# A change to a kernel

A Trainium2 kernel in raw Bass. Each change is traced through the code before it is run; then its result is given, and at the end why.

## The inputs

From the reference program:

~~~python
D_MODEL = 2048
BATCH = 1
SEQ = 256
DEPTH = 1
DEC_BATCH = 8
DEC_SEQ = 4
PAST_LEN = 2048
PAGE_SIZE = 128
CONV_WIDTH = D_MODEL // 2
CONV_K = 3
POOL_WIDTH = D_MODEL // 2
POOL_WINDOWS = (2, 4, 8, 16)
N_POOL_GROUPS = 4
POOL_GROUP = POOL_WIDTH // N_POOL_GROUPS
POOL_STATE = 15
CHUNK = 128
GMLP_WIDTH = D_MODEL // 2
GMLP_HEAD = 128
GMLP_HEADS = GMLP_WIDTH // GMLP_HEAD
N_BRANCH = 3
IN_COLS = 3 * CONV_WIDTH + POOL_WIDTH + 2 * GMLP_WIDTH + N_BRANCH * D_MODEL
N_GROUPS_MOE = 4
EXP_PER_GROUP = 4
N_EXPERTS = N_GROUPS_MOE * EXP_PER_GROUP
TOP_K = 2
D_FF_EXPERT = D_MODEL // 4
EPS = 1e-6
kernel_name = 'hybrid_conv_pool_gmlp_hmoe_step'
_drawn_inputs = setup_inputs
def setup_inputs(seed: int = 0) -> dict:
    key = jax.random.key(seed)
    ks = jax.random.split(key, 32)
    f32 = jnp.float32
    def nrm(k, shape, scale=1.0):
        return jax.random.normal(k, shape, f32) * scale
    D = D_MODEL
    return {
        'x_prompt': nrm(ks[0], (BATCH, SEQ, D)),
        'x_sample': nrm(ks[1], (DEC_BATCH, DEC_SEQ, D)),
        'c_prompt': nrm(ks[2], (BATCH, D)),
        'c_sample': nrm(ks[3], (DEC_BATCH, D)),
        'state_conv': nrm(ks[4], (DEPTH, DEC_BATCH, CONV_K - 1, CONV_WIDTH)),
        'state_pool': nrm(ks[5], (DEPTH, DEC_BATCH, POOL_STATE, POOL_WIDTH)),
        'w_ada': nrm(ks[6], (DEPTH, D, 6 * D), 0.2 * D ** -0.5),
        'b_ada': nrm(ks[7], (DEPTH, 6 * D), 0.01),
        'g_norm1': 1.0 + nrm(ks[8], (DEPTH, D), 0.05),
        'w_in': nrm(ks[9], (DEPTH, D, IN_COLS), D ** -0.5),
        'conv_w': nrm(ks[10], (DEPTH, CONV_K, CONV_WIDTH), CONV_K ** -0.5),
        'pool_w': nrm(ks[11], (DEPTH, N_POOL_GROUPS, POOL_GROUP, POOL_GROUP), POOL_GROUP ** -0.5),
        'pool_scale': 1.0 + nrm(ks[12], (DEPTH, POOL_WIDTH), 0.1),
        'g_v': 1.0 + nrm(ks[13], (DEPTH, GMLP_WIDTH), 0.05),
        'w_s': nrm(ks[14], (DEPTH, GMLP_HEADS, CHUNK, CHUNK), CHUNK ** -0.5),
        'b_s': 1.0 + nrm(ks[15], (DEPTH, GMLP_HEADS, CHUNK), 0.1),
        'w_br': nrm(ks[16], (DEPTH, N_BRANCH, CONV_WIDTH, D), CONV_WIDTH ** -0.5),
        'w_o': nrm(ks[17], (DEPTH, D, D), D ** -0.5),
        'g_norm2': 1.0 + nrm(ks[18], (DEPTH, D), 0.05),
        'w_rg': nrm(ks[19], (DEPTH, D, N_GROUPS_MOE), D ** -0.5),
        'b_rg': nrm(ks[20], (DEPTH, N_GROUPS_MOE), 0.01),
        'w_re': nrm(ks[21], (DEPTH, D, N_EXPERTS), D ** -0.5),
        'b_re': nrm(ks[22], (DEPTH, N_EXPERTS), 0.01),
        'w_gate': nrm(ks[23], (DEPTH, N_EXPERTS, D, D_FF_EXPERT), D ** -0.5),
        'w_up': nrm(ks[24], (DEPTH, N_EXPERTS, D, D_FF_EXPERT), D ** -0.5),
        'w_down': nrm(ks[25], (DEPTH, N_EXPERTS, D_FF_EXPERT, D), D_FF_EXPERT ** -0.5),
        'g_final': 1.0 + nrm(ks[26], (D,), 0.05),
    }
def setup_inputs(seed=0):
    import zlib
    import numpy as np
    out = dict(_drawn_inputs(seed))
    spreads = {}
    factors = {'b_ada': 2.971,
     'pool_scale': 4.403,
     'b_s': 4.389,
     'g_norm2': 4.323,
     'b_rg': 8.0,
     'b_re': 8.0}
    for name, (base, spread) in spreads.items():
        noise = np.random.default_rng([zlib.crc32(name.encode()), seed]).standard_normal(out[name].shape)
        drawn = base * np.exp(spread * noise) if base else spread * noise
        out[name] = __import__('jax').numpy.asarray(drawn.astype(out[name].dtype))
    for name, factor in factors.items():
        out[name] = (out[name] * factor).astype(out[name].dtype)
    return out
~~~

## The kernel

This version passes the check below. Parts that the changes do not touch are left out, as marked.

~~~python
from contextlib import ExitStack
import concourse.bass as bass
from concourse import mybir
from concourse.bass import ds
F32 = mybir.dt.float32
F32R = mybir.dt.float32r
I32 = mybir.dt.int32
ALU = mybir.AluOpType
ACT = mybir.ActivationFunctionType
AX_X = mybir.AxisListType.X
P = 128
D = 2048
KT = D // P
TP = 256
NB, NL = 8, 4
TS = NB * NL
T = TP + TS
TT = [(0, P), (P, P), (TP, TS)]
NSEQ = 1 + NB
W = D // 2
WT = W // P
NPAR = 4
PST = 15
HALF = 8
NSPL = 3
NE, EPG, NG = 16, 4, 4
NR = NG + NE
# ... lines 28 to 34 stand in the diff
SQ_BEFORE = 5
ADA1_BLOCKS = 8
ADA_CHUNKS = 4
MIX_TILES = 48
MIX_RING = 6
# ... lines 40 to 47 left out
SH1, SC1, GT1, SH2, SC2, GT2 = (KT * i for i in range(6))
class Tally:
    def __init__(self, eng, sem):
        self.eng, self.sem, self.n, self.at = eng, sem, 0, None
# ... lines 52 to 56 left out
    def link(self, ins):
        ins.then_inc(self.sem, 1)
        self.after()
    def after(self):
        if self.at is None:
            self.n += 1
            self.eng.wait_ge(self.sem, self.n)
        else:
            self.k += 1
            self.eng.wait_ge(self.sem, self.reg * self.per + (self.at + self.k))
def build(nc, x_in, c_in, conv_in, pool_in, par_in, inv_in, w_ada, w_mix, w_gt, w_br, w_o, pool_w, w_s, b_s,
          w_r, b_r, w_gate, w_up, w_down, y_out, conv_out, pool_out, v_out):
    ctx = ExitStack()
    with ctx:
# ... lines 71 to 73 left out
        def size(shape):
            n = 4
            for s in shape[1:]:
                n *= s
            return n
        def region(off, end, *parts):
            out = []
            for name, shape, dt in parts:
                out.append(at(name, off, shape, dt))
                off += (size(shape) + 31) // 32 * 32
            assert off <= end, (parts[0][0], off, end)
            return out
        UNITS = [(t_, q) for q in range(4) for t_ in range(3)]
        BANK_OF = (2, 3, 4, 5, 6, 7, 4, 5, 6, 7, 2, 3)
# ... lines 88 to 90 left out
        o_h = o_s + 2 * NSPL * HALF * P * 4 + 2 * KB
        o_y = o_h + 2 * KT * T * 4
        o_p = o_y + 3 * KT * T * 4
        o_end = 229344 - base
# ... lines 95 to 98 left out
        dring = [at(f"dring{k}", 8 * KB * k, [P, D]) for k in range(12)]
        wst, = region(48 * KB, 52 * KB, ("wst", [P, WT, P], F32))
        merged, = region(o_m, o_s, ("merged", [P, KT, T], F32))
        o_x = o_m
        zzs, cst, ctmp, pp, pa, pb_, pps0, pps1, pst0, pst1 = region(
# ... lines 104 to 109 left out
        vsq, = region(o_x, o_x + 12 * KB, ("vsq", [P, WT, T], F32))
        vtok, = region(o_x, o_x + 12 * KB, ("vtok", [P, 3, W], F32))
        bd, bs = region(o_x + 12 * KB, o_s, ("bd", [TS, WT, TS], F32), ("bs", [P, WT, P], F32))
        wh, wl = region(o_s, o_h, ("wh", [P, NSPL, HALF, P], F32R), ("wl", [P, NSPL, HALF, P], F32R))
        hh, hl = region(o_h, o_y, ("hh", [P, KT, T], F32R), ("hl", [P, KT, T], F32R))
        mh, ml = region(o_h, o_y, ("mh", [P, KT, T], F32R), ("ml", [P, KT, T], F32R))
        proj, = region(o_y, o_p, ("proj", [P, MIX_TILES, T], F32))
        ysp, = region(o_y, o_p, ("ysp", [P, MIX_TILES, T], F32R))
# ... lines 118 to 131 stand in the diff
            ("w4", [P, 4], F32), ("br", [P, NR], F32), ("valid", [P, 3], F32), ("lg", [P, 3, NR], F32),
# ... lines 133 to 139 stand in the diff
        a1, a2, v_var, v_rs, v_t = region(
            o_q2, o_end, ("a1", [P, KT, NSEQ], F32), ("a2", [P, KT, NSEQ], F32), ("v_var", [P, T], F32),
            ("v_rs", [P, T], F32), ("v_t", [P, T], F32))
# ... lines 143 to 150 stand in the diff
            return tlo_a[0:TS, f0:f0 + n] if f0 < TLO_A else tlo_b[0:TS, f0 - TLO_A:f0 - TLO_A + n]
        print('FREE', o_end - o_q)
        bank = [ctx.enter_context(nc.psum_tensor(f"bank{k}", [P, 512], F32)) for k in range(8)]
        def sem(name):
            return ctx.enter_context(nc.semaphore(name))
        x_loaded, c_loaded, par_loaded, mixpar_loaded, x1_loaded = (
            sem(n) for n in ("x_loaded", "c_loaded", "par_loaded", "mixpar_loaded", "x1_loaded"))
        slot_loaded = [sem(f"slot_loaded{k}") for k in range(12)]
        mix_loaded = [sem(f"mix_loaded{k}") for k in range(MIX_RING)]
        br_loaded = sem("br_loaded")
        ada_loaded = [sem("ada_loaded0"), sem("ada_loaded1")]
        pps_loaded = [sem("pps_loaded0"), sem("pps_loaded1")]
        stores = sem("stores")
        pst_stored = [sem("pst_stored0"), sem("pst_stored1")]
        v_stored, conv_stored = sem("v_stored"), sem("conv_stored")
        w_used = sem("w_used")
        ada_used = sem("ada_used")
        ada_sel = sem("ada_sel")
        sums_done, pool_mm, vtr_done, mix_mm = (sem(n) for n in ("sums_done", "pool_mm", "vtr_done", "mix_mm"))
        logit_sums, logits_done, htr_done, rank_done = (sem(n) for n in ("logit_sums", "logits_done", "htr_done", "rank_done"))
        gath_done, tr_done, st_done, scat_done, moe_used = (
            sem(n) for n in ("gath_done", "tr_done", "st_done", "scat_done", "moe_used"))
        sq_ready, std_ready, part_ready, hh_ready, hi_ready = (
            sem(n) for n in ("sq_ready", "std_ready", "part_ready", "hh_ready", "hi_ready"))
        hp_ready = sem("hp_ready")
# ... lines 176 to 190 stand in the diff
        def mix_unit(it, k):
            if k >= 2 * MIX_RING:
                it, k = it + 1, k - 2 * MIX_RING
            s, h = k // 2, k % 2
            return (mixw[s][:, HALF * h:HALF * (h + 1), :], mix_loaded[s], it * 16 + 16, it * (2 * MIX_RING) + k, k % NSPL)
# ... lines 196 to 205 left out
                v, k = v + 1, k - 6
            s, h = k // 2, k % 2
            return (mixw[s][:, HALF * h:HALF * (h + 1), :], mix_loaded[s], v * 16 + 16 * (MIX_IT + KT + 1),
                    v * 6 + (WO_BASE + k), k % NSPL)
        def mix_then_gates(it, k):
# ... lines 211 to 217 stand in the diff
        @block.sync
        def _(sp):
            sp.dma_start(xa[:], x_in).then_inc(x_loaded, 16)
            sp.dma_start(cT[:], c_in).then_inc(c_loaded, 16)
            sp.dma_start(par[:], par_in).then_inc(par_loaded, 16)
# ... lines 223 to 229 left out
            with sp.Fori(0, 3) as it:
                for k in range(8):
                    sp.wait_ge(ada_used, it * 8 + (k + 1))
                    sp.dma_start(ring8[k][:], ada_src(ds(it + (1 + 4 * (k // 4)), 1), k % 4))\
# ... lines 234 to 249 left out
            with sp.Fori(1, MIX_IT) as it:
                for k in range(MIX_RING):
                    sp.wait_ge(lo_ready, it * 12 + (2 * k + 2 - 12))
                    sp.dma_start(mixw[k][:], w_mix[ds(it * MIX_RING + k, 1)].rearrange("a p k c -> p (a k) c"))\
                        .then_inc(mix_loaded[k], 16)
            def gate_load(ot, n, at_value):
                sp.wait_ge(lo_ready, at_value)
                sp.dma_start(mixw[n][:], w_gt[ds(ot * 3 + n, 1)].rearrange("a p k c -> p (a k) c"))\
                    .then_inc(mix_loaded[n], 16)
            def br_load(ot):
                sp.wait_ge(lo_ready, ot * GATE_HALVES + MIX_HALVES)
                sp.dma_start(brw[:], w_br[ds(ot, 1)].rearrange("a p k c -> p (a k) c")).then_inc(br_loaded, 16)
            def ada_load(ot, j):
                sp.wait_ge(ada_used, ot * 4 + (32 + j - 1))
                sp.dma_start(adaw[j % 2][:], ada_src(ds(ot + ADA1_BLOCKS, 1), j))\
# ... lines 265 to 301 left out
            sp.wait_ge(merged_ready, KT + 1)
# ... lines 303 to 314 left out
            with sp.Fori(1, NE) as n:
                for c in range(12):
                    sp.wait_ge(moe_used, n * 12 + (c + 1 - 12))
                    expert_load(n, c)
            sp.wait_ge(rounds_ready, 1)
            rounds = sp.value_load(rnd[0:1, 0:1], min_val=1, max_val=-(-T // CAP))
            with sp.If(rounds > 1):
                with sp.Fori(1, rounds) as r:
                    with sp.Fori(0, NE) as n:
                        for c in range(12):
                            sp.wait_ge(moe_used, r * (12 * NE) + n * 12 + (c + 1 - 12))
                            expert_load(n, c)
            for q in range(4):
                sp.wait_ge(y_ready, q + 1)
# ... lines 329 to 336 left out
        def _(gp):
# ... lines 338 to 357 left out
            select(bd[:], [[0, WT], [1, TS]], 0, -1, ALU.is_ge, 0.0).then_inc(masked, 1)
# ... lines 359 to 364 left out
            for f in range(WT):
# ... lines 366 to 383 left out
                gp.tensor_tensor(yl, bg, yh.bitcast(F32), ALU.subtract).then_inc(ya_ready, 1)
# ... lines 385 to 411 left out
                chain.link(gp.tensor_tensor(p_t[:, 0:TP], mean[:, 16:NPP], pp[:, 16:NPP], ALU.subtract))
                gp.tensor_tensor(p_s, mean_s[:, :, 16:20], ps_[:, :, 16:20], ALU.subtract).then_inc(d_ready, 1)
# ... lines 414 to 419 left out
            for f in range(WT):
# ... lines 421 to 424 left out
                gp.tensor_tensor(ysp[:, 4 * f + 2, :], proj[:, 4 * f + 2, :],
                                 ysp[:, 4 * f + 3, :].bitcast(F32), ALU.subtract).then_inc(ybs_ready, 1)
            gp.wait_ge(v_stored, 16)
            gp.wait_ge(vtr_done, 6)
            for f in range(WT):
# ... lines 430 to 432 left out
                gp.tensor_tensor(ysp[:, 5 * WT + f, :], proj[:, 5 * WT + f, :],
                                 ysp[:, 4 * WT + f, :].bitcast(F32), ALU.subtract).then_inc(ycs_ready, 1)
            gp.wait_ge(ada_sel, ADA1_BLOCKS + KT + 1)
# ... lines 436 to 443 left out
            gp.tensor_tensor(hs, hs, v_rs[:, TP:T].unsqueeze(1).broadcast_to([P, KT, TS]), ALU.mult)\
                .then_inc(hs_ready, 1)
            hs4 = hs.rearrange("p f (b l) -> p f b l", l=NL)
            gp.wait_ge(hs_ready, 1)
            gp.tensor_tensor(hs4, hs4, mod[:, SH2:SH2 + KT, 1:NSEQ].unsqueeze(3).broadcast_to([P, KT, NB, NL]),
                             ALU.add).then_inc(hs_ready, 1)
# ... lines 450 to 466 stand in the diff
            for f in range(3, KT, 4):
                chain.link(gp.tensor_scalar(h2[:, f, :], x1[:, f, :], par[:, C_GF + f:C_GF + f + 1], 0.0, ALU.mult, ALU.add))
            gp.wait_ge(rs_ready, 2)
            for f in range(3, KT, 4):
                gp.tensor_tensor(h2[:, f, :], h2[:, f, :], v_rs[:], ALU.mult).then_inc(yp_ready, 1)
        @block.scalar
        def _(act):
            act.sem_inc(tile_saved, MIX_RING)
            act.sem_inc(sig_ready, 3)
            for s in from_one["scalar"]:
                act.sem_inc(s, 1)
            def split_hi(unit):
# ... lines 479 to 481 left out
                act.activation(wh[:, b], src, ACT.Copy).then_inc(hi_ready, 1)
# ... lines 483 to 485 left out
            def save_part(n):
                act.wait_ge(ada_used, n * 4 + 4)
                act.wait_ge(ada_sel, n + 1)
                act.activation(part[:], bank[6][:], ACT.Copy).then_inc(part_ready, 1)
# ... lines 490 to 499 left out
            for q in range(4):
# ... lines 501 to 504 left out
                act.activation(hh[:, 4 * q:4 * q + 4, :], xa[:, 4 * q:4 * q + 4, :], ACT.Copy).then_inc(hh_ready, 1)
            for k in range(NSPL):
                split_hi(mix_unit(0, k))
            def mix_step(it, s, unit):
                split_hi(unit(it, 2 * s + 3))
                act.wait_ge(w_used, it * 12 + (2 * s + 2 + NSPL))
                act.activation(proj[:, ds(it * MIX_RING + s, 1), :].rearrange("p a t -> p (a t)"),
                               bank[s][:, 0:T], ACT.Copy).then_inc(tile_saved, 1)
# ... lines 513 to 516 left out
            def save_vtok(u):
                tt, half_ = u // 2, u % 2
                n = TT[tt][1]
# ... lines 520 to 522 left out
            for s in range(MIX_RING):
                mix_step(MIX_IT - 1, s, mix_then_gates)
                if s == 0:
                    for f in range(WT):
                        act.wait_ge(pool_mm, f + 1)
                        act.activation(proj[:, 4 * f + 2, :], bank[6 + f % 2][:, 0:T], ACT.Copy,
# ... lines 529 to 538 left out
            def merged_heads(q):
                act.wait_ge(merged_ready, 4 * q + 4 + 1)
                act.activation(mh[:, 4 * q:4 * q + 4, :], merged[:, 4 * q:4 * q + 4, :], ACT.Copy).then_inc(mh_ready, 1)
            def gates_step(ot, unit):
                for n in range(3):
                    split_hi(unit(ot, 2 * n + 3))
                    act.wait_ge(w_used, ot * GATE_HALVES + (MIX_HALVES + 2 * n + 2 + NSPL))
                    act.wait_ge(merged_ready, ot + 1)
# ... lines 547 to 563 left out
            for f in range(KT):
                act.wait_ge(h_ready, 4 + f + 1)
                act.activation(h2[:, f, 0:TP], h2[:, f, 0:TP], ACT.Identity, bias=mod[:, SH2 + f, 0:1])\
                    .then_inc(hp_ready, 1)
            act.wait_ge(logit_sums, 1)
            act.activation(lgp[:], bank[1][:, 0:T], ACT.Copy).then_inc(lgp_ready, 1)
            def take(u):
                t_, q = UNITS[u]
                n = TT[t_][1]
                act.wait_ge(htr_done, u + 1)
                b = bank[BANK_OF[u]]
                if u not in BY_GPSIMD:
                    last = act.activation(thi[0:n, t_, 512 * q:512 * q + 512], b[0:n, :], ACT.Copy)
                else:
# ... lines 578 to 584 stand in the diff
            act.wait_ge(exp_in, 1)
            act.activation(sc[:, :, 31:36], sc[:, :, 26:31], ACT.Exp).then_inc(exp_ready, 1)
            for u in range(8, 12):
                take(u)
            def experts(i):
                for q in range(4):
                    act.wait_ge(gath_done, i * 8 + (2 * q + 1) + 1)
                    act.activation(xg[:, 4 * q:4 * q + 2, :],
                                   bank[4].rearrange("p (a n) -> p a n", a=2) if q % 2 == 0 else
                                   bank[6].rearrange("p (a n) -> p a n", a=2), ACT.Copy).then_inc(xg_a, 1)
                for e in range(EPG):
                    m1 = i * EPG + (e + 1)
                    act.wait_ge(moe_used, m1 * 12 - 4)
                    act.wait_ge(tr_done, i * EPG + e + 1)
                    act.activation(gus[:], bank[0][:], ACT.Copy).then_inc(gu_saved, 1)
                    act.wait_ge(st_done, m1 + 1)
                    act.activation(sT[e % 2][:], bank[0][:, 0:T], ACT.Copy).then_inc(st_ready, 1)
                    act.wait_ge(tr_done, m1 + 1)
                    act.wait_ge(hid_ready, i * EPG + e + 1)
# ... lines 604 to 610 stand in the diff
                with act.Fori(0, NG) as g:
                    experts(r * NG + g)
            for j in range(8):
                act.wait_ge(acc_ready, rounds * (8 * NE) + (j + 2))
                for f in (j, 8 + j):
# ... lines 616 to 618 left out
        def _(dve):
            chain = Tally(dve, dch)
            dve.sem_inc(x1_ready, 3)
            for s in from_one["vector"]:
                dve.sem_inc(s, 1)
            def tt(out, a, b, op):
                return dve.tensor_tensor(out, a, b, op)
            def split_lo(unit):
                src, _, _, u, b = unit
                dve.wait_ge(hi_ready, u + 1)
                tt(wl[:, b], src, wh[:, b].bitcast(F32), ALU.subtract).then_inc(lo_ready, 1)
# ... lines 630 to 638 left out
            def seqs(ap):
                return ap[:, 1:NSEQ].unsqueeze(2).broadcast_to([P, NB, NL])
            def save_mod(n, chunk):
                dve.wait_ge(ada_sel, n + 1 + 1)
                bias = par[:, ds(chunk, 4)].unsqueeze(2).broadcast_to([P, 4, NSEQ])
                tt(mod[:, ds(chunk, 4), :], bank[7][:, 0:4 * NSEQ].rearrange("p (c s) -> p c s", s=NSEQ), bias, ALU.add)\
                    .then_inc(mod_ready, 1)
            def scales(a, first, g, k0, n):
                chain.link(dve.scalar_tensor_tensor(
                    a[:, k0:k0 + n, :], mod[:, first + k0:first + k0 + n, :], 1.0,
                    par[:, g + k0:g + k0 + n].unsqueeze(2).broadcast_to([P, n, NSEQ]), ALU.add, ALU.mult))
            def modulate(x, a, shift, q):
                sl = slice(4 * q, 4 * q + 4)
                def seqs4(ap):
                    return ap[:, :, 1:NSEQ].unsqueeze(3).broadcast_to([P, 4, NB, NL])
# ... lines 654 to 659 left out
            rsqrt(bank[0][:, 0:T], D, 1)
            chain.link(tt(xa[:], xa[:], v_rs[:].unsqueeze(1).broadcast_to([P, KT, T]), ALU.mult))
            dve.wait_ge(par_loaded, 48)
            for q in range(4):
                save_mod(2 * q, SH1 + 4 * q)
                save_mod(2 * q + 1, SC1 + 4 * q)
                dve.wait_ge(mod_ready, 2 * q + 3)
# ... lines 667 to 670 left out
                tt(hl[:, sl, :], xa[:, sl, :], hh[:, sl, :].bitcast(F32), ALU.subtract).then_inc(hl_ready, 1)
# ... lines 672 to 700 left out
            def merged_rests(q):
                dve.wait_ge(mh_ready, q + 1)
                sl = slice(4 * q, 4 * q + 4)
                tt(ml[:, sl, :], merged[:, sl, :], mh[:, sl, :].bitcast(F32), ALU.subtract).then_inc(ml_ready, 1)
            def gates_step(ot, unit):
# ... lines 706 to 724 left out
                tt(dst, dst, gt[:, 0, :], ALU.add).then_inc(merged_ready, 1)
# ... lines 726 to 731 left out
            def save_x1(v, s):
                o1 = ds(v * 3 + s, 1)
                gate1 = mod[:, ds(v * 3 + (GT1 + s), 1), :].rearrange("p a s -> p (a s)")
# ... lines 735 to 738 left out
                chain.link(tt(smp(v_t[:, 0:TS]), smp(bank[s][:, TP:T]), seqs(gate1), ALU.mult))
                tt(dst[:, TP:T], dst[:, TP:T], v_t[:, 0:TS], ALU.add).then_inc(x1_ready, 1)
# ... lines 741 to 756 left out
            chain.link(tt(h2[:, :, TP:T].rearrange("p f (b l) -> p f b l", l=NL),
                          x1[:, :, TP:T].rearrange("p f (b l) -> p f b l", l=NL),
                          a2[:, :, 1:NSEQ].unsqueeze(3).broadcast_to([P, KT, NB, NL]), ALU.mult))
            dve.wait_ge(sums_done, 3)
            rsqrt(bank[2][:, 0:T], D, 3)
            dve.sem_inc(rs_ready, 1)
            for f in range(KT):
                dve.scalar_tensor_tensor(h2[:, f, 0:TP], x1[:, f, 0:TP], a2[:, f, 0:1], v_rs[:, 0:TP], ALU.mult,
                                         ALU.mult).then_inc(h_ready, 1)
            def rest(u):
# ... lines 767 to 778 stand in the diff
            for t_, (_, n) in enumerate(TT):
                last = tt(lg[0:n, t_, :], bank[0][0:n, 32 * t_:32 * t_ + NR], br[0:n, :], ALU.add)
            chain.link(last)
            def col(a, n=1):
                return sc[:, :, a:a + n]
            def wide(ap, n):
                return ap.broadcast_to([P, 3, n])
            def reduce(out, src, op):
                chain.link(dve.tensor_reduce(out, src, AX_X, op))
            def top_of(src, m, eq, one, w):
                reduce(col(m), src, ALU.max)
                chain.link(tt(col(eq, 4), src, wide(col(m), 4), ALU.is_equal))
                chain.link(tt(col(eq, 4), col(eq, 4), w4[:].unsqueeze(1).broadcast_to([P, 3, 4]), ALU.mult))
# ... lines 792 to 795 left out
            chain.link(tt(col(26, 4), lg[:, :, 0:4], wide(col(G_MAX), 4), ALU.subtract))
            by_group = mk[:].rearrange("p t (g j) -> p t g j", g=NG)
            def spread(dst, four):
                dve_ = dst.rearrange("p t (g j) -> p t g j", g=NG)
                return tt(dve_, col(OHG, 4).unsqueeze(3).broadcast_to([P, 3, NG, EPG]),
                          four.unsqueeze(2).broadcast_to([P, 3, NG, EPG]), ALU.mult)
            chain.link(tt(by_group, lg[:, :, 4:20].rearrange("p t (g j) -> p t g j", g=NG),
                          col(OHG, 4).unsqueeze(3).broadcast_to([P, 3, NG, EPG]), ALU.mult))
# ... lines 804 to 807 left out
            tt(col(30), col(M2), col(M1), ALU.subtract).then_inc(exp_in, 1)
# ... lines 809 to 820 left out
            chain.link(tt(col(OHG, 4), col(OHG, 4), valid[:].unsqueeze(2).broadcast_to([P, 3, 4]), ALU.mult))
            spread(mk[:], col(OH1, 4)).then_inc(mk_ready, 1)
# ... lines 823 to 825 left out
            chain.link(dve.scalar_tensor_tensor(rk[:, :, 0:NE], bank[1][:, 0:3 * NE].rearrange("p (t e) -> p t e", e=NE),
                                                1.0, mk[:], ALU.add, ALU.mult))
            chain.link(dve.tensor_scalar(rk[:, :, 0:NE], rk[:, :, 0:NE], -1.0, None, ALU.add))
            dve.tensor_scalar(rk[:, :, NE:NE + EPG], rk[:, :, 0:EPG], -float(CAP), None, ALU.add)
            def one_hot(four):
                tt(oh[:].rearrange("p t (e c) -> p t e c", e=EPG),
                   iota[:].unsqueeze(1).unsqueeze(1).broadcast_to([P, 3, EPG, CAP]),
                   rk[:, :, four].unsqueeze(3).broadcast_to([P, 3, EPG, CAP]), ALU.is_equal).then_inc(oh_ready, 1)
            one_hot(slice(0, EPG))
            chain.link(dve.tensor_reduce(sc[:, 0, 8:8 + NE], bank[1][:, 64:64 + 3 * NE].rearrange(
                "p (t e) -> p e t", e=NE), AX_X, ALU.add))
            dve.tensor_scalar(sc[:, 0, 1:6], iota[:, 0:5], float(CAP), None, ALU.mult)
            chain.link(dve.tensor_reduce(sc[:, 0, 0:1], sc[:, 0, 8:8 + NE], AX_X, ALU.max))
            chain.link(tt(sc[:, 0, 1:6], sc[:, 0, 0:1].broadcast_to([P, 5]), sc[:, 0, 1:6], ALU.is_gt))
            chain.link(dve.tensor_reduce(sc[:, 0, 6:7], sc[:, 0, 1:6], AX_X, ALU.add))
            dve.tensor_copy(rnd[:, 0:1], sc[:, 0, 6:7]).then_inc(rounds_ready, 1)
            for u in range(8, 12):
                rest(u)
            def save_scat(j, total):
                dve.wait_ge(scat_done, total + (j + 1))
                b = 4 + 2 * (j % 2)
                for h in range(2):
                    last = tt(smp(scaled[:, j % 2, h, :]), smp(bank[b + h][:, TP:T]), seqs(mod[:, GT2 + 8 * h + j, :]), ALU.mult)
# ... lines 849 to 854 left out
                tt(x1[:].rearrange("p (h j) t -> p h j t", h=2)[:, :, j, TP:T],
                   x1[:].rearrange("p (h j) t -> p h j t", h=2)[:, :, j, TP:T], scaled[:, j % 2], ALU.add).then_inc(acc_ready, 1)
            def experts(i, g):
                chain.loop(i, 8 * EPG)
                four = ds(g * EPG, EPG)
                dve.wait_ge(oh_ready, i + 1)
                dve.wait_ge(st_done, i * EPG + 1)
                tt(gc[:], oh[:].bitcast(F32).rearrange("p t (e c) -> p t e c", e=EPG),
                   cb[:, :, four].unsqueeze(3).broadcast_to([P, 3, EPG, CAP]), ALU.mult).then_inc(gc_ready, 1)
                for q in range(4):
# ... lines 865 to 884 stand in the diff
                with dve.Fori(0, NG) as g:
                    experts(r * NG + g, g)
                dve.tensor_scalar(rk[:], rk[:], -float(CAP), None, ALU.add).then_inc(round_ready, 1)
                dve.wait_ge(round_ready, r + 1)
            chain.loop(rounds, 8 * EPG * NG)
            for j in range(8):
                save_scat(j, rounds * (8 * NE))
            dve.wait_ge(sums_done, 4)
            rsqrt(bank[0][:, 0:T], D, 4)
            dve.sem_inc(rs_ready, 1)
            for q in range(4):
# ... lines 896 to 898 left out
                last.then_inc(y_ready, 1)
        @block.tensor
        def _(pe):
            pe.sem_inc(w_used, NSPL)
            for s in from_one["tensor"]:
                pe.sem_inc(s, 1)
            mm = pe.matmul
            def sums(src, n, b, q_of):
                for f in range(n):
# ... lines 908 to 910 left out
                    last = mm(bank[b][:, 0:T], ones[:], src[:, f, :], start=f == 0, stop=f == n - 1)
                last.then_inc(sums_done, 1)
            sums.quarter = 0
            def ada_chunk(buf, j, loaded, value):
                pe.wait_ge(loaded, value)
                for q in range(4):
                    last = mm(bank[6][32 * q:32 * q + 32, :], cT[:, 4 * j + q, :], buf[:, q, :], start=j == 0,
                              stop=j == ADA_CHUNKS - 1, tile_position=(0, 32 * q))
                last.then_inc(ada_used, 1)
            def ada_select(n):
                pe.wait_ge(part_ready, n + 1 + 1)
                pe.wait_ge(mod_ready, n + 1)
                for c in range(4):
                    last = mm(bank[7][:, NSEQ * c:NSEQ * c + NSEQ], part[:, P * c:P * c + P], sel[:, 0:NSEQ], start=True, stop=True)
                last.then_inc(ada_sel, 1)
# ... lines 926 to 928 left out
            with pe.Fori(0, ADA1_BLOCKS // 2) as it:
                for b in range(2):
                    n = it * 2 + b
                    pe.wait_ge(part_ready, n + 1)
# ... lines 933 to 935 left out
            def half(unit, b, hi, lo, first, start, stop):
                _, _, _, u, s = unit
                pe.wait_ge(lo_ready, u + 1)
                for k in range(HALF):
                    out = bank[b][:, 0:T]
                    mm(out, wh[:, s, k, :], hi[:, first + k, :], start=start and k == 0, stop=False)
                    mm(out, wh[:, s, k, :], lo[:, first + k, :], start=False, stop=False)
                    last = mm(out, wl[:, s, k, :], hi[:, first + k, :], start=False, stop=stop and k == HALF - 1)
# ... lines 944 to 956 left out
            def vtr(u):
                tt, half_ = u // 2, u % 2
                c0, n = TT[tt]
# ... lines 960 to 988 left out
            for h in range(WT):
# ... lines 990 to 996 left out
                mm(b[:, TP:T], vtok[0:TS, 2, P * h:P * h + P], bd[:, h, :], start=True, stop=True).then_inc(mix_mm, 1)
# ... lines 998 to 1003 left out
            def gates_step(ot):
                for n in range(3):
                    pe.wait_ge(sig_ready, ot * 3 + (n + 1))
                    tile(gate_unit, ot, 2 * n, n, hh, hl)
                    if n == 0:
                        pe.wait_ge(part_ready, ot + ADA1_BLOCKS + 1)
# ... lines 1010 to 1013 left out
                pe.wait_ge(merged_ready, ot + 1)
# ... lines 1015 to 1031 left out
            mm(bank[2][:, 0:T], ones[:], sqs[:], start=True, stop=False)
            pe.wait_ge(sq15_ready, 1)
            mm(bank[2][:, 0:T], ones[:], lgp[:], start=False, stop=True).then_inc(sums_done, 1)
            def logits(q):
                for c in range(4):
                    pe.wait_ge(hp_ready, 4 + 4 * q + c + 1)
                    last = mm(bank[1][32 * c:32 * c + 32, 0:T], wr[:, 4 * q + c, :], h2[:, 4 * q + c, :], start=q == 0,
                              stop=q == 3, tile_position=(0, 32 * c))
                if q == 3:
                    last.then_inc(logit_sums, 1)
            def pieces_read(n):
                pe.wait_ge(thi_ready, n)
                pe.wait_ge(tlo_ready, sum(u not in BY_GPSIMD for u in range(n)))
            def turn(units):
                for u in units:
                    t_, q = UNITS[u]
                    c0, n = TT[t_]
                    if u >= 6:
                        pieces_read(BANK_OF[:u].index(BANK_OF[u]) + 1)
                    for f in range(4):
                        last = mm(bank[BANK_OF[u]][0:n, P * f:P * f + P], h2[:, 4 * q + f, c0:c0 + n], ident[:],
# ... lines 1053 to 1059 left out
            for t_, (c0, n) in enumerate(TT):
                last = mm(bank[0][0:n, 32 * t_:32 * t_ + NR], lgp[:, c0:c0 + n], sel[:], start=True, stop=True)
            last.then_inc(logits_done, 1)
            turn(range(1, 10))
            pe.wait_ge(mk_ready, 1)
            marks = mk[:].rearrange("p t e -> p (t e)")
            mm(bank[1][:, 0:3 * NE], tri[:], marks, start=True, stop=False)
            mm(bank[1][:, NE:3 * NE].rearrange("p (t e) -> p t e", e=NE), ones[:],
               mk[:, 0:1, :].broadcast_to([P, 2, NE]), start=False, stop=False)
            mm(bank[1][:, 2 * NE:3 * NE], ones[:], mk[:, 1, :], start=False, stop=True)
            mm(bank[1][:, 64:64 + 3 * NE], ones[:], marks, start=True, stop=True).then_inc(rank_done, 1)
            turn((10, 11))
            def scatter(j, e_before, total):
                b = 4 + 2 * (j % 2)
# ... lines 1074 to 1081 stand in the diff
                pe.wait_ge(acc_ready, i * (8 * EPG) + 1)
                def gather(dp):
                    b = 4 + dp % 4
                    if dp >= 4:
                        pe.wait_ge(xg_d if dp % 2 else xg_a, i * 4 + (dp // 2 - 1))
                    for d in range(2):
                        f0 = P * (2 * dp + d)
                        for t_, (_, n) in enumerate(TT):
                            mm(bank[b][:, 256 * d:256 * d + 256], thi[0:n, t_, f0:f0 + P], oh[0:n, t_, :],
                               start=t_ == 0, stop=False)
                            last = mm(bank[b][:, 256 * d:256 * d + 256], rest_rows(t_, f0, P), oh[0:n, t_, :],
                                      start=False, stop=t_ == 2)
                    last.then_inc(gath_done, 1)
                for dp in range(4):
                    if dp == 2:
                        pieces_read(10)
                    gather(dp)
                for e in range(EPG):
                    m = i * EPG + e
                    slots = slice(CAP * e, CAP * e + CAP)
# ... lines 1102 to 1107 stand in the diff
                        gate, up = ring8[(2 * c + 3) % 12], ring8[(2 * c + 4) % 12]
                        if e == 0:
                            pe.wait_ge(xg_a, i * 4 + (c + 1))
                            pe.wait_ge(xg_d, i * 4 + (c + 1))
                        for k in range(4):
                            kt = 4 * c + k
                            a = mm(bank[0][0:CAP, :], xg[:, kt, slots], gate[:, k, :], start=kt == 0, stop=kt == KT - 1,
                                   tile_position=(0, 0))
                            b = mm(bank[0][CAP:2 * CAP, :], xg[:, kt, slots], up[:, k, :], start=kt == 0,
                                   stop=kt == KT - 1, tile_position=(0, CAP))
                        a.then_inc(moe_used, 1)
                        b.then_inc(moe_used, 1)
                        if c == 0 and e == 0:
                            pieces_read(12)
                            pe.wait_ge(tlp_ready, 2 * len(BY_GPSIMD) + 1)
                            for dp in range(4, 8):
                                gather(dp)
                        if c == 1:
# ... lines 1126 to 1133 stand in the diff
                        scatter(j, e + 1, m * 8)
# ... lines 1135 to 1143 stand in the diff
                    for j in (6, 7):
                        scatter(j, e + 1, m * 8)
                    pe.wait_ge(hid_ready, m + 1 + 1)
                    for c in range(FT):
                        k = (c + 11) % 12
                        pe.wait_ge(slot_loaded[k], m * 16 + (16 + slot_uses(k)))
                        for b in range(2):
                            for h in range(2):
                                last = mm(bank[2 + b][CAP * h:CAP * h + CAP, :], hid[:, c, :],
                                          dring[k][:, 1024 * h + 512 * b:1024 * h + 512 * b + 512], start=c == 0,
                                          stop=c == FT - 1, tile_position=(0, CAP * h))
                        last.then_inc(moe_used, 1)
            pieces_read(8)
            pe.wait_ge(tlp_ready, 6)
            pe.wait_ge(rounds_ready, 1)
            rounds = pe.value_load(rnd[0:1, 0:1], min_val=1, max_val=-(-T // CAP))
# ... lines 1160 to 1167 stand in the diff
                if j >= 3:
                    pe.wait_ge(sqs_ready, j - 3 + 2)
                    last = mm(bank[0][:, 0:T], ones[:], sq4[:, j - 3, :], start=j == 3, stop=j == 10)
            last.then_inc(sums_done, 1)
def kernel(x_prompt, x_sample, c_prompt, c_sample, state_conv, state_pool, w_ada, b_ada, g_norm1, w_in,
# ... lines 1173 to 1186 left out
    x = np.concatenate([x_prompt.reshape(TP, D), x_sample.reshape(TS, D)]).T
    c = np.pad(np.concatenate([c_prompt, c_sample]).T, ((0, 0), (0, 32 - NSEQ)))
# ... lines 1189 to 1194 left out
    inv = np.broadcast_to(inv, (P, NPAR, 16))
# ... lines 1196 to 1209 left out
    outs = {"y": (P, KT, T), "conv_state": (P, WT, 1 + NB, 2), "pool_state": (WT, P, (1 + NB) * PST), "v": (P, WT, TS)}
# ... lines 1211 to 1215 left out
    y = got["out_y"].transpose(2, 1, 0).reshape(T, D)
# ... lines 1217 to 1219 left out
    return (y[:TP].reshape(1, TP, D), y[TP:].reshape(NB, NL, D), conv[:1][None], pool[:1][None], conv[1:][None],
            pool[1:][None], v)
~~~

## The check

Each version is built for the chip and then run in the instruction-level simulator with its race detector on. The run must end, and the outputs must be finite and agree with the reference within bounds. A version can fail by a data race, a semaphore race, a deadlock, NaN or inf, wrong values, a read of memory that it has not written, or a refusal by the build. The simulator fills memory that was never written with NaN and refuses most reads of bytes that still belong to an earlier tile.

## Change 1, to the kernel above

~~~diff
--- before.py
+++ after.py
@@ -28,7 +28,7 @@
 FF = D // 4
 FT = FF // P
 CAP = 64
-TLO_A = 1280
+TLO_A = 1536
 EPS = 1e-6
 BIG = 3.0e38
 KB = 1024
@@ -118,14 +118,13 @@
         xa, sq1 = region(o_y, o_p, ("xa", [P, KT, T], F32), ("sq1", [P, KT, T], F32))
         x1, = region(o_y, o_p, ("x1", [P, KT, T], F32))
         h2, = region(o_y + 2 * KT * T * 4, o_p, ("h2", [P, KT, T], F32))
-        thi, ye, sT0, sT1, tlo_a = region(
-            o_h, o_y, ("thi", [P, 3, D], F32R), ("ye", [P, D // 2], F32), ("sT0", [P, T], F32), ("sT1", [P, T], F32),
+        thi, yhi, sT0, tlo_a = region(
+            o_h, o_y, ("thi", [P, 3, D], F32R), ("yhi", [P, D // 2], F32R), ("sT0", [P, T], F32R),
             ("tlo_a", [P, TLO_A], F32R))
         sq4, = region(o_h, o_y, ("sq4", [P, KT, T], F32))
         tlo, gus = region(o_y + KT * T * 4, o_y + 2 * KT * T * 4, ("tlo", [P, 2, D], F32R), ("gus", [P, FF], F32))
         xg, hid, sg = region(o_y + 2 * KT * T * 4, o_p, ("xg", [P, KT, EPG * CAP], F32), ("hid", [P, FT, CAP], F32),
                              ("sg", [P, FT, CAP], F32))
-        sT = [sT0, sT1]
         lasting = (
             ("wr", [P, KT, 32], F32), ("mod", [P, 6 * KT, NSEQ], F32), ("par", [P, N_PAR], F32), ("ident", [P, P], F32),
             ("ones", [P, P], F32), ("tri", [P, P], F32), ("iota", [P, CAP], F32), ("sel", [P, NR], F32),
@@ -133,7 +132,10 @@
             ("mk", [P, 3, NE], F32), ("cb", [P, 3, NE], F32), ("rk", [P, 3, NE + EPG], F32),
             ("sc", [P, 3, 40], F32), ("rnd", [P, 8], I32))
         wr, mod, par, ident, ones, tri, iota, sel, w4, br, valid, lg, mk, cb, rk, sc, rnd = region(o_p, o_end, *lasting)
-        scaled, = region(o_p, o_p + size([P, KT, 32]), ("scaled", [P, 2, 2, TS], F32))
+        scaled, wb = region(o_p, o_p + size([P, KT, 32]), ("scaled", [P, 2, 2, TS], F32),
+                            ("wb", [P, EPG * CAP], F32))
+        sT1, = region(o_p + size([P, KT, 32]), o_p + size([P, KT, 32]) + size([P, SH2, NSEQ]), ("sT1", [P, T], F32R))
+        sT = [sT0, sT1]
         o_q = o_p + sum((size(shape) + 31) // 32 * 32 for _, shape, _ in lasting)
         cT, part = region(o_q, o_end, ("cT", [P, KT, 32], F32), ("part", [P, 512], F32))
         o_q2 = o_q + 4 * KB
@@ -143,8 +145,9 @@
         sig, gt = region(o_q2, o_end, ("sig", [P, 3, T], F32), ("gt", [P, 2, T], F32))
         pw, inv = region(o_q2, o_end, ("pw", [P, NPAR, 2, 2, P], F32), ("inv", [P, NPAR, 16], F32))
         sqs, sqt, lgp = region(o_q, o_q2, ("sqs", [P, T], F32), ("sqt", [P, T], F32), ("lgp", [P, T], F32))
-        oh, gc, tlo_b = region(o_q, o_end, ("oh", [P, 3, EPG * CAP], F32R), ("gc", [P, 3, EPG, CAP], F32),
-                               ("tlo_b", [P, D - TLO_A], F32R))
+        oh, gc, tlo_b, ylo = region(o_q, o_end, ("oh", [P, 3, EPG * CAP], F32R), ("gc", [P, 3, EPG, CAP], F32),
+                                    ("tlo_b", [P, D - TLO_A], F32R), ("ylo", [P, D // 2], F32R))
+        pieces, = region(o_h + size([P, 3, D]), o_y, ("pieces", [P, 2, 512], F32))
         def rest_rows(t_, f0, n):
             if t_ < 2:
                 return tlo[:, t_, f0:f0 + n]
@@ -176,15 +179,16 @@
         tile_saved = sem("tile_saved")
         yb_ready, vtok_a, sig_ready, mh_ready, thi_ready, exp_ready, lgp_ready = (
             sem(n) for n in ("yb_ready", "vtok_a", "sig_ready", "mh_ready", "thi_ready", "exp_ready", "lgp_ready"))
-        xg_a, gu_saved, sg_ready, st_ready, ye_a = (
-            sem(n) for n in ("xg_a", "gu_saved", "sg_ready", "st_ready", "ye_a"))
+        xg_a, gu_saved, sg_ready, st_ready, yhi_ready = (
+            sem(n) for n in ("xg_a", "gu_saved", "sg_ready", "st_ready", "yhi_ready"))
         dch, var_ready, mod_ready, h_ready, hl_ready, lo_ready, rs_ready = (
             sem(n) for n in ("dch", "var_ready", "mod_ready", "h_ready", "hl_ready", "lo_ready", "rs_ready"))
         vn_ready, vtok_d, yc_ready, merged_ready, ml_ready, x1_ready, tlo_ready, sq15_ready = (
             sem(n) for n in ("vn_ready", "vtok_d", "yc_ready", "merged_ready", "ml_ready", "x1_ready", "tlo_ready", "sq15_ready"))
-        exp_in, mk_ready, rounds_ready, oh_ready, gc_ready, xg_d, hid_ready, ye_d, acc_ready, round_ready, y_ready = (
+        exp_in, mk_ready, rounds_ready, oh_ready, gc_ready, xg_d, hid_ready, ylo_ready, acc_ready, round_ready, y_ready = (
             sem(n) for n in ("exp_in", "mk_ready", "rounds_ready", "oh_ready", "gc_ready", "xg_d", "hid_ready",
-                             "ye_d", "acc_ready", "round_ready", "y_ready"))
+                             "ylo_ready", "acc_ready", "round_ready", "y_ready"))
+        wb_done, wb_ready, sgw_ready = sem("wb_done"), sem("wb_ready"), sem("sgw_ready")
         pch, consts, masked, ya_ready, d_ready, ybs_ready, ycs_ready, sqs_ready, hs_ready, tlp_ready, yp_ready = (
             sem(n) for n in ("pch", "consts", "masked", "ya_ready", "d_ready", "ybs_ready", "ycs_ready", "sqs_ready",
                              "hs_ready", "tlp_ready", "yp_ready"))
@@ -211,7 +215,7 @@
             return mix_unit(it, k) if it < MIX_IT - 1 or k < 2 * MIX_RING else gate_unit(0, k - 2 * MIX_RING)
         def gates_then_wo(ot, k):
             return gate_unit(ot, k) if ot < KT - 1 or k < GATE_HALVES else wo_unit(0, k - GATE_HALVES)
-        from_one = {"tensor": (ada_sel, tr_done, gath_done, st_done), "scalar": (part_ready, st_ready, ye_a), "vector": (mod_ready, merged_ready, hid_ready, acc_ready, ye_d)}
+        from_one = {"tensor": (ada_sel, tr_done, gath_done, st_done), "scalar": (part_ready, st_ready), "vector": (mod_ready, merged_ready, hid_ready, acc_ready, ylo_ready)}
         def slot_uses(k):
             return 16 * (ADA1_BLOCKS // 2) if k < 8 else 0
         block = ctx.enter_context(nc.Block())
@@ -450,17 +454,14 @@
             for k, u in enumerate(BY_GPSIMD):
                 t_, q = UNITS[u]
                 n = TT[t_][1]
-                piece = ye[0:n, 512 * (k % 2):512 * (k % 2) + 512]
+                piece = pieces[0:n, k % 2, :]
                 gp.wait_ge(thi_ready, u + 1)
                 gp.tensor_copy(thi[0:n, t_, 512 * q:512 * q + 512], piece).then_inc(tlp_ready, 1)
                 gp.wait_ge(tlp_ready, 2 * k + 1)
-                for f in (0, 256):
-                    f0 = 512 * q + f
-                    last = gp.tensor_tensor(rest_rows(t_, f0, 256), piece[:, f:f + 256],
-                                            thi[0:n, t_, f0:f0 + 256].bitcast(F32), ALU.subtract)
-                last.then_inc(tlp_ready, 1)
+                gp.tensor_tensor(rest_rows(t_, 512 * q, 512), piece, thi[0:n, t_, 512 * q:512 * q + 512].bitcast(F32),
+                                 ALU.subtract).then_inc(tlp_ready, 1)
             gp.wait_ge(tlp_ready, 2 * len(BY_GPSIMD))
-            gp.memset(ye[:], 0.0).then_inc(tlp_ready, 1)
+            gp.memset(yhi[:].bitcast(F32), 0.0).then_inc(tlp_ready, 1)
             for j in range(8):
                 gp.wait_ge(sq_ready, SQ_BEFORE + 2 * j + 2)
                 gp.tensor_tensor(sq4[:, j, :], sq4[:, j, :], sq4[:, 8 + j, :], ALU.add).then_inc(sqs_ready, 1)
@@ -578,7 +579,7 @@
                     k = BY_GPSIMD.index(u)
                     if k >= 2:
                         act.wait_ge(tlp_ready, 2 * k - 2)
-                    last = act.activation(ye[0:n, 512 * (k % 2):512 * (k % 2) + 512], b[0:n, :], ACT.Copy)
+                    last = act.activation(pieces[0:n, k % 2, :], b[0:n, :], ACT.Copy)
                 last.then_inc(thi_ready, 1)
             for u in range(8):
                 take(u)
@@ -604,7 +605,8 @@
                     act.activation(sg[:], bank[1].rearrange("p (f c) -> p f c", f=FT)[:, :, 0:CAP], ACT.Silu)\
                         .then_inc(sg_ready, 1)
                     act.wait_ge(moe_used, m1 * 12)
-                    act.activation(ye[:, 0:512], bank[2][:], ACT.Copy).then_inc(ye_a, 1)
+                    for b in range(2):
+                        act.activation(yhi[:, 512 * b:512 * b + 512], bank[2 + b][:], ACT.Copy).then_inc(yhi_ready, 1)
             act.wait_ge(rounds_ready, 1)
             rounds = act.value_load(rnd[0:1, 0:1], min_val=1, max_val=-(-T // CAP))
             with act.Fori(0, rounds) as r:
@@ -767,12 +769,10 @@
                 t_, q = UNITS[u]
                 n = TT[t_][1]
                 dve.wait_ge(thi_ready, u + 1)
-                for f in (0, 256):
-                    f0 = 512 * q + f
-                    last = tt(rest_rows(t_, f0, 256), bank[BANK_OF[u]][0:n, f:f + 256],
-                              thi[0:n, t_, f0:f0 + 256].bitcast(F32), ALU.subtract)
-                last.then_inc(tlo_ready, 1)
-            dve.memset(sT[1][:], 0.0)
+                tt(rest_rows(t_, 512 * q, 512), bank[BANK_OF[u]][0:n, :], thi[0:n, t_, 512 * q:512 * q + 512].bitcast(F32),
+                   ALU.subtract).then_inc(tlo_ready, 1)
+            dve.memset(ylo[:].bitcast(F32), 0.0)
+            dve.memset(sT[1][:].bitcast(F32), 0.0)
             chain.link(dve.memset(lg[:], 0.0))
             rest(1)
             dve.wait_ge(logits_done, 1)
@@ -865,20 +865,30 @@
                     dve.wait_ge(gath_done, i * 8 + (2 * q + 2) + 1)
                     dve.tensor_copy(xg[:, 4 * q + 2:4 * q + 4, :],
                                     bank[5 if q % 2 == 0 else 7].rearrange("p (a n) -> p a n", a=2)).then_inc(xg_d, 1)
+                dve.wait_ge(wb_done, i + 1)
+                dve.tensor_copy(wb[:], bank[1][:, 0:EPG * CAP]).then_inc(wb_ready, 1)
                 for e in range(EPG):
                     m1 = i * EPG + (e + 1)
                     for j in range(6):
                         save_scat(j, i * (8 * EPG) + 8 * e)
-                    if e == EPG - 1:
-                        dve.wait_ge(gc_ready, i + 1)
-                        one_hot(ds(g * EPG + EPG, EPG))
+                    if e == 0:
+                        dve.wait_ge(wb_ready, i + 1)
                     dve.wait_ge(sg_ready, m1)
+                    tt(sg[:], sg[:], wb[:, CAP * e:CAP * e + CAP].unsqueeze(1).broadcast_to([P, FT, CAP]), ALU.mult)\
+                        .then_inc(sgw_ready, 1)
+                    dve.wait_ge(sgw_ready, m1)
                     tt(hid[:], sg[:], bank[1].rearrange("p (f c) -> p f c", f=FT)[:, :, CAP:2 * CAP], ALU.mult)\
                         .then_inc(hid_ready, 1)
                     for j in (6, 7):
                         save_scat(j, i * (8 * EPG) + 8 * e)
-                    dve.wait_ge(moe_used, m1 * 12)
-                    dve.tensor_copy(ye[:, 512:1024], bank[3][:]).then_inc(ye_d, 1)
+                    if e == EPG - 1:
+                        dve.wait_ge(gc_ready, i + 1)
+                        dve.wait_ge(st_done, m1 + 1)
+                        one_hot(ds(g * EPG + EPG, EPG))
+                    for b in range(2):
+                        dve.wait_ge(yhi_ready, i * (2 * EPG) + (2 * e + b + 1))
+                        tt(ylo[:, 512 * b:512 * b + 512], bank[2 + b][:], yhi[:, 512 * b:512 * b + 512].bitcast(F32),
+                           ALU.subtract).then_inc(ylo_ready, 1)
             dve.wait_ge(rounds_ready, 1)
             rounds = dve.value_load(rnd[0:1, 0:1], min_val=1, max_val=-(-T // CAP))
             with dve.Fori(0, rounds) as r:
@@ -1074,8 +1084,9 @@
                 pe.wait_ge(acc_ready, total + max(j - 1, 0) + 1)
                 for h in range(2):
                     rows = slice(64 * h, 64 * h + 64)
-                    last = mm(bank[b + h][:, 0:T], ye[rows, P * j:P * j + P], sT[e_before % 2][rows, :], start=True,
-                              stop=True, tile_position=(64 * h, 0))
+                    for part_, y in enumerate((yhi, ylo)):
+                        last = mm(bank[b + h][:, 0:T], y[rows, P * j:P * j + P], sT[e_before % 2][rows, :],
+                                  start=part_ == 0, stop=part_ == 1, tile_position=(64 * h, 0))
                 last.then_inc(scat_done, 1)
             def experts(i):
                 pe.wait_ge(oh_ready, i + 1)
@@ -1102,6 +1113,10 @@
                     pe.wait_ge(st_ready, m + 1)
                     if e == 0:
                         pe.wait_ge(gc_ready, i + 1)
+                        for t_, (_, n) in enumerate(TT):
+                            last = mm(bank[1][:, 0:EPG * CAP], ones[0:n, :], gc[0:n, t_].rearrange("p e c -> p (e c)"),
+                                      start=t_ == 0, stop=t_ == 2)
+                        last.then_inc(wb_done, 1)
                     for c in range(4):
                         pe.wait_ge(slot_loaded[(2 * c + 3) % 12], m * 16 + (16 + slot_uses((2 * c + 3) % 12)))
                         pe.wait_ge(slot_loaded[(2 * c + 4) % 12], m * 16 + (16 + slot_uses((2 * c + 4) % 12)))
@@ -1126,8 +1141,7 @@
                             if e == 0:
                                 pe.wait_ge(xg_a, i * 4 + 4)
                                 pe.wait_ge(xg_d, i * 4 + 4)
-                            pe.wait_ge(ye_a, m + 1)
-                            pe.wait_ge(ye_d, m + 1)
+                            pe.wait_ge(ylo_ready, 2 * m + 1)
                         if c > 0:
                             scatter(c - 1, e + 1, m * 8)
                     for j in (3, 4, 5):
@@ -1135,9 +1149,11 @@
                     pe.wait_ge(gu_saved, m + 1)
                     for t_, (c0, n) in enumerate(TT):
                         for h in range(2):
-                            last = mm(bank[0][CAP * h:CAP * h + CAP, c0:c0 + n], gc[0:n, t_, e], ident[0:n, 0:n],
+                            last = mm(bank[0][CAP * h:CAP * h + CAP, c0:c0 + n], oh[0:n, t_, slots].bitcast(F32), ident[0:n, 0:n],
                                       start=True, stop=True, tile_position=(0, CAP * h))
                     last.then_inc(st_done, 1)
+                    if e == 0:
+                        pe.wait_ge(wb_ready, i + 1)
                     for f in range(FT):
                         last = mm(bank[1][:, P * f:P * f + P], gus[:, P * f:P * f + P], ident[:], start=True, stop=True)
                     last.then_inc(tr_done, 1)
@@ -1160,8 +1176,7 @@
             with pe.Fori(0, rounds) as r:
                 with pe.Fori(0, NG) as g:
                     experts(r * NG + g)
-            pe.wait_ge(ye_a, rounds * NE + 1)
-            pe.wait_ge(ye_d, rounds * NE + 1)
+            pe.wait_ge(ylo_ready, rounds * (2 * NE) + 1)
             for j in range(11):
                 if j < 8:
                     scatter(j, NE - 1, rounds * (8 * NE))
~~~

### Trace

1. Hunks in order.
   - `TLO_A` goes 1280→1536.
   - At `o_h`: `thi, yhi, sT0, tlo_a`.
   - `wb` joins `scaled` over `wr`. `sT1` moves over the head of `mod`.
   - `ylo` follows a shorter `tlo_b`. `pieces` is placed after `thi`.
   - Semaphores `yhi_ready`, `ylo_ready`, `wb_done`, `wb_ready`, `sgw_ready` appear. `ye_a` and `ye_d` go.
   - gp uses `pieces`, subtracts 512 columns at once and clears `yhi`. ACT `take` writes `pieces`. ACT copies banks 2 and 3 into `yhi`.
   - DVE `rest` uses one subtract and clears `ylo` and `sT[1]`. It copies bank 1 to `wb`, scales `sg`, moves `one_hot` later and writes `ylo`.
   - PE scatters two pieces, forms the slot weights in bank 1, transposes `oh` instead of `gc`, and has changed waits.

2. Space at `o_h`. The window is 2·16·288·4 = 36864 bytes. New parts are 24576 + 4096 + 1152 + 6144 = 35968, so they fit. `pieces` starts at 24576 and is 4096 long, exactly `yhi`. `sT0` and `tlo_a` lie beyond it.

3. Space at `wr`: 16·32·4 = 2048 bytes; `scaled` 512 plus `wb` 1024 is 1536. `sT1` needs 1152 of 48·9·4 = 1728. It covers `mod` chunks 0..31, which are SH1 and SC1. `GT1` starts at 32 and `GT2` is later, so `save_scat`'s gate is untouched.

4. Space at `o_q`: `oh` 3072, `gc` 3072, `tlo_b` 2048, `ylo` 4096, total 12288. Is `o_end` far enough? The surviving `pw, inv` region needs 4096 + 8192 + 256 = 12544 under the same assert, so 12288 fits.

5. Who else lives under `ylo` (o_q+8192..12288)? `v_t` is at 7552..8704, and `sig`/`gt` and `pw` belong to earlier phases. The `ylo` memset follows `rsqrt(bank[2]...)` and the `h2` loop on DVE. `v_rs` ends at 7552, so gp's multiply by it is clear of `ylo`. The last `rsqrt` runs after `sums_done` 4, which follows the last scatter. The omitted lines of `save_scat` cannot be read, but `v_t` already lay under the old `tlo_b`, which gathers read in every group.

6. Does `tlo_b` indexing hold? Units are 512 wide. q=0,1,2 give f0 = 0, 512, 1024, ending at 1536 in `tlo_a`. q=3 gives f0 = 1536, offset 0..512 in `tlo_b`. No piece straddles, so dropping the 256 split is sound.

7. Are `sT1` and `ylo` zero before the first scatter? PE at m=0 waits `ylo_ready` ≥ 1, which the initial `sem_inc` meets, so that wait orders nothing. PE, however, entered `experts` by `pe.wait_ge(oh_ready, i + 1)`. That increment comes from a DVE instruction after the memsets, and after `chain.link(dve.memset(lg[:], 0.0))` waited. The Trainium skill's PSUM page calls the VectorE queue strict FIFO, and the link adds a wait. `yhi` is covered by gp's memset as the increment 2·len+1, awaited at c=0, e=0, before the first scatter at c=1. SH1 and SC1 served the first norm, whose results feed everything up to `thi_ready`.

8. Slot weights. PE at e=0 waits `gc_ready` i+1, then accumulates three products `ones[0:n, :]` by `gc[0:n, t_]` in bank 1 columns 0..255, first one `start`, last `stop`. Each slot has at most one token, so every partition gets that token's weight. Prior bank 1 readers: for i=0 the DVE rank reductions precede `gc` in DVE order. For i>0 PE had waited `hid_ready` before the previous down product. DVE waits `wb_done` i+1 and copies. PE waits `wb_ready` i+1 before the `gus` transposes write bank 1. No bank 1 conflict remains.

9. Could that make a cycle? DVE reaches `wb_done` after four `xg` copies. Those need gathers 5 and 7, which PE issues after c=0 of e=0, past the weight products. PE needs `wb_ready` only after all c. PE's scatters wait `acc_ready` with `max(j-1,0)`, and DVE gives these in `save_scat` after the `wb` copy, which has no dependence on scatters. All can proceed.

10. `sg` scaling: `sg[P,4,64]` times `wb` columns 64e..64e+63 broadcast over f. `sgw_ready` starts at 0 and DVE waits m1: e=0 gives 1, group 1 e=2 gives 7, the last in round 0 gives 16. Waiting closes the read-after-write. ACT's next `sg` write waits `hid_ready` i·4+e+1, counting the initial one, so the previous product is finished. `wb` RAW is closed by `wb_ready` at e=0; its next rewrite is on the same queue with waits between. Weighted hidden values give weighted outputs, since down is linear.

11. `gc` and `oh` reuse. `gc` is now read only by the weight products. DVE rewrites it after `st_done` ≥ i·4+1; at i=1 that is 5, meaning all four transposes of group 0, later than the weights on PE. `oh` is now read up to e=3's transposes. The moved `one_hot` waits `st_done` m1+1; at i=0, e=3 this is 5, i.e. initial 1 plus four. That closes it. PE's next group waits `oh_ready` i+1. The later `rk` subtraction follows on DVE after `yhi_ready` and `ylo` work.

12. The transpose: `oh[0:n, t_, slots]` with `slots` 64 wide, against `ident[0:n, 0:n]`, both viewed F32. Output is 64 rows at 0 and 64, as before. ACT's copy to F32R keeps 0 and 1 exact.

13. `yhi`/`ylo` for first, middle and last expert. ACT waits `moe_used` m1·12 (8 from gate/up, 4 from down), then writes both halves, `yhi_ready` from 0. DVE waits i·8+2e+b+1: 1 and 2 at first; 13 and 14 at i=1, e=2; 31 and 32 at i=3, e=3. ACT on bank 3 while DVE reads bank 2 is a different bank. Same-bank ACT and DVE reads are ordered by `yhi_ready`. PE waits `ylo_ready` 2m+1: initial 1 plus 2m, and finally rounds·32+1. This also frees banks 2 and 3 before the next down product, and orders DVE's reads of `yhi` before ACT's next write. Old scatters on PE precede the down products; the Trainium skill's TensorE page says matmuls complete in program order.

14. Operands of the scatter: `y[rows, P*j:...]` F32R, `sT` F32R, 64 rows at 0 and 64, 288 columns in one bank, M=128. Both operands have one dtype. `part_` 0 starts and 1 stops, within the same row tile and bank; h uses bank b+h. High plus low against exact ones keeps almost full precision. The clears write 0.0 through `bitcast(F32)`, whose bits are valid in either type. The Trainium skill does not say whether a builder objects to that producer.

15. `ye_a`/`ye_d` waits all went with their increments, and `from_one` is consistent. `chain.loop(i, 8 * EPG)` still matches, since no link was added inside `experts`. gp's `pieces` reuse keeps `2 * k - 2`. gp clears `yhi` only after `tlp_ready` 2·len.

16. Weighing: no fault was found. The riskiest new access is PE's read of `oh` in e=3's transposes against the next `one_hot`, closed by `dve.wait_ge(st_done, m1 + 1)`. Residual risk lies in float32r operand rules and in unseen users of the reused bytes. The forecast is a pass.

Verdict before the run: it passes the check (chance of passing: 83 in 100).

### Result

The version failed with a data race.

~~~text
RaceCondition: Single-core race (core 0)
WRITE(rk_134) without proper synchronization with prior op READ(rk_134) which is DVE instruction #1308, but this WRITE is only synchronized with DVE instructions through #1304.
Prior Instruction I-3243 : DVE TensorTensor out=[dt.float32r@oh_154_set:[[768, 128], [1, 768]]] in=[dt.float32@iota_126_set:[[64, 128], [0, 3], [0, 4], [1, 64]], dt.float32@rk_134_set:R[DVE_tmp_3248][[60, 128], [20, 3], [1, 4], [0, 64]]] op=AluOpType.is_equal  update:S[oh_ready]++1
Current Instruction I-3258 : DVE TensorScalarPtr out=[dt.float32@rk_134_set:[[60, 128], [1, 60]]] in=[dt.float32@rk_134_set:[[60, 128], [1, 60]], -64] op0=AluOpType.add reverse0=False op1=AluOpType.bypass reverse1=False apply_transpose=False is_tensor_scalar_addr=False is_scalar_tensor_tensor=False is_tensor_tensor_scan=False negate_second_output=False  update:S[round_ready]++1
~~~

## Trying a fix

The message names two DVE instructions. #1308, the `one_hot` TensorTensor that increments `oh_ready`, reads `rk`; the later `rk[:] - CAP` TensorScalarPtr, which increments `round_ready`, writes it while synchronized only through DVE #1304. The change moved `one_hot` behind `save_scat` of 6 and 7. Their chain waits, likely one per `save_scat` in the left-out lines by the count `8 * EPG`, therefore no longer follow it. After the move come only `yhi_ready` waits, signalled by ACT without needing this `one_hot`, and two unwaited `ylo` subtracts. Queue order does not order the read before the write. The repair must wait for this completion before `rk` changes. `oh_ready` counts one initial one-hot and one per group, so after round r it is `r * NG + (NG + 1)`. The wait belongs at the write: moving `one_hot` back would reopen its race with the transposes reading `oh`.

~~~diff
--- before.py
+++ after.py
@@ -895,4 +895,5 @@
                 with dve.Fori(0, NG) as g:
                     experts(r * NG + g, g)
+                dve.wait_ge(oh_ready, r * NG + (NG + 1))
                 dve.tensor_scalar(rk[:], rk[:], -float(CAP), None, ALU.add).then_inc(round_ready, 1)
                 dve.wait_ge(round_ready, r + 1)
~~~

The count is 5 after round 0 and 9 after round 1, exactly the increments already issued on DVE, so the wait is reachable and covers the last `one_hot` of the round. No bytes move and no other count changes. Of the other new DVE reuses, the overwrite of `wb` and the read of the scaled `sg` are covered by `sgw_ready`, and the rewrite of `gc` by `st_done`. The remaining risk is a fault in the final scatters or the closing norm, which the first run had not reached. Chance of passing: 88 in 100.

The patched version passed the check.

The run confirms that waiting for the round's last `one_hot` closes the reported race and that nothing later fails the check; the patched version was not run on a chip. The patch cures the fault. It gives up only a possible overlap between that read and the `rk` write, once a round, and keeps the whole change. That the `save_scat` chain waits gave the earlier order was partly a guess at left-out lines. Moving `one_hot` back reopens the race on `oh` only if it goes without its new `dve.wait_ge(st_done, m1 + 1)`; moved together with that wait, it would still follow the transposes.

## Why change 1 failed

The message's rule decides: between two DVE instructions such as these, a write after a read needs observed completion. Before the change, `dve.wait_ge(moe_used, m1 * 12)` led back through PE to `hid_ready`, raised after `one_hot`.

A chip would likely be unharmed (not run). The Trainium skill's Vector engine page measured that one intervening DVE op removed a stale read-after-write, and here two stand between the pair.

The trace in hindsight. Step 11 went wrong. It traced the moved `one_hot` only for the buffer it writes, `oh`, and dismissed the buffer it reads: "The later `rk` subtraction follows on DVE after `yhi_ready` and `ylo` work." Program order was taken as enough, without asking which completions those waits prove.

Following the wait back would have shown it: `yhi_ready` comes after `act.wait_ge(moe_used, m1 * 12)`, and PE reached that through `pe.wait_ge(hid_ready, m + 1 + 1)`, whose product is now issued before `one_hot`. In the failing version the only printed DVE wait on `oh_ready`, `dve.wait_ge(oh_ready, i + 1)`, stands at the top of each group; at g = 3 it proves only the earlier `one_hot` calls, and the next one comes after the `rk` write. `Tally` itself waits after every link, a sign that this code orders same-engine dependences by semaphore.

Step 15 noted that the `ye_a`/`ye_d` waits went with their increments, but no step listed the removed `dve.wait_ge(moe_used, m1 * 12)` and what it had covered. Step 16 then named `oh` as the riskiest access, when `rk` was the open one. Steps 3, 4 and 13 hold in their sums and counts, and the patched version passed with them unchanged.

To carry over. When an instruction is moved past the one whose semaphore later waits lead back to, check its inputs as well as its output: for the next writer of each input, and for the next reader or writer of the output, even on the same VectorE, ScalarE or GpSimd queue, look for an explicit drain or follow a wait back to an increment on the moved compute instruction or on a later compute instruction of its engine.
